# A change to a kernel

A Trainium2 kernel in Tile. Each change is traced through the code before it is run; then its result is given, and at the end why.

## The inputs

From the reference program:

~~~python
D_MODEL = 1024
BATCH = 1
SEQ = 256
DEPTH = 1
N_META = 16
DN_HEADS = 4
DN_HEAD_DIM = 128
DN_WIDTH = DN_HEADS * DN_HEAD_DIM
DN_CONV = 4
DN_CHUNK = 64
SB_HEADS = 8
SB_HEAD_DIM = 64
SB_WIDTH = SB_HEADS * SB_HEAD_DIM
SB_BLOCK = 128
N_BRANCH = 2
IN_COLS = 4 * DN_WIDTH + 2 * DN_HEADS + 3 * SB_WIDTH + N_BRANCH * D_MODEL
SPLIT_POINTS = [3 * DN_WIDTH, 4 * DN_WIDTH, 4 * DN_WIDTH + DN_HEADS, 4 * DN_WIDTH + 2 * DN_HEADS,
                4 * DN_WIDTH + 2 * DN_HEADS + 3 * SB_WIDTH]
COL_DN_V0 = 2 * DN_WIDTH
COL_SB_V0 = 4 * DN_WIDTH + 2 * DN_HEADS + 2 * SB_WIDTH
N_GROUPS = 4
EXPERTS_PER_GROUP = 8
TOP_K_IN_GROUP = 2
EXPERT_FF = 256
DEEPNORM_ALPHA = (2.0 * DEPTH) ** 0.25
DEEPNORM_BETA = (8.0 * DEPTH) ** -0.25
LN_EPS = 1e-5
RMS_EPS = 1e-6
kernel_name = "hybrid_gdn_stickbreak_hiermoe_block"
~~~

The reference program's inputs, by name, type and shape:

~~~text
x: float32 [1, 256, 1024]
meta_tokens: float32 [16, 1024]
ln_emb_g: float32 [1024]
ln_emb_b: float32 [1024]
w_in: float32 [1, 1024, 5640]
b_gate: float32 [1, 2, 1024]
dn_conv_w: float32 [1, 4, 1536]
dn_a_log: float32 [1, 4]
dn_dt_bias: float32 [1, 4]
dn_norm_g: float32 [1, 128]
w_branch_dn: float32 [1, 512, 1024]
w_branch_sb: float32 [1, 512, 1024]
w_out: float32 [1, 1024, 1024]
ln1_g: float32 [1, 1024]
ln1_b: float32 [1, 1024]
router_group_w: float32 [1, 1024, 4]
router_group_b: float32 [1, 4]
router_expert_w: float32 [1, 4, 1024, 8]
router_expert_b: float32 [1, 4, 8]
expert_w_gate: float32 [1, 4, 8, 1024, 256]
expert_w_up: float32 [1, 4, 8, 1024, 256]
expert_w_down: float32 [1, 4, 8, 256, 1024]
ln2_g: float32 [1, 1024]
ln2_b: float32 [1, 1024]
~~~

## The kernel

This version passes the check below. Parts that the changes do not touch are left out, as marked.

~~~python
from contextlib import ExitStack
import concourse.bass as bass
import concourse.tile as tile
from concourse import mybir
from concourse._compat import with_exitstack
F32 = mybir.dt.float32
F32R = mybir.dt.float32r
BF16 = mybir.dt.bfloat16
I32 = mybir.dt.int32
U32 = mybir.dt.uint32
AF = mybir.ActivationFunctionType
ALU = mybir.AluOpType
AX = mybir.AxisListType
PSUM = bass.MemoryType.PSUM
P = 128
D = 1024
KT = 8
NM = 16
NT = 256
L = NM + NT
HD = 4
HS = 8
NG = 4
EG = 8
NE = NG * EG
FF = 256
CAP = 64
QC = 32
NSLOT = 2 * NT
GU_EX, DN_EX = 4, 3
GU_EE, GU_MP = 2, 1
# ... lines 32 to 43 stand in the diff
NEG = -1.0e30
def f32(ap):
    return ap.bitcast(F32)
def bc(ap, shape):
    return ap.broadcast_to(shape)
def weave(fill, *chains):
    done = [0.0] * len(chains)
    live = [True] * len(chains)
    for _ in fill:
        for i, (g, n) in enumerate(chains):
            done[i] += n
            while live[i] and done[i] >= 1.0:
                done[i] -= 1.0
                live[i] = next(g, "end") != "end"
def drain(g):
    for _ in g:
        pass
@with_exitstack
def block_kernel(ctx: ExitStack, tc: tile.TileContext, io, out, dbg=None):
    nc = tc.nc
    V, A, G, T, S = nc.vector, nc.scalar, nc.gpsimd, nc.tensor, nc.sync
    ctx.enter_context(tc.manual_schedule(engines={mybir.EngineType.Pool}))
    A.preload_act_table_set("silu_and_others")
    const = ctx.enter_context(tc.tile_pool(name="const", bufs=1))
    psp_cm = tc.tile_pool(name="psp", bufs=1, space=PSUM)
    psp = psp_cm.__enter__()
    PB = {"acc": 2, "gd": 3, "sb": 3}
    def ps(tag, name):
        return psp.tile([P, 512], F32, tag=tag, bufs=PB[tag], name=name)
    def v4(t):
        return t.rearrange("p (h t) -> p h t", h=HD)
    late_cm = tc.tile_pool(name="late", bufs=1)
    lt = ctx.enter_context(late_cm)
    rg = ctx.enter_context(tc.tile_pool(name="rg", bufs=1, reuse_waits="tile"))
    br_cm = tc.tile_pool(name="br", bufs=1)
    br = br_cm.__enter__()
    ht_cm = tc.tile_pool(name="ht", bufs=1)
    ht = ht_cm.__enter__()
    pools = {"hx": ctx.enter_context(tc.tile_pool(name="hx", bufs=1, side="right", reuse_waits="tile"))}
    glp = ctx.enter_context(tc.tile_pool(name="glp", bufs=1, side="right", reuse_waits="tile"))
    x0_cm = tc.tile_pool(name="x0", bufs=1)
    x0 = x0_cm.__enter__()
    hx = pools["hx"].tile([P, 2048], F32, name="h1", tag="rd", bufs=1).rearrange("p (t d) -> p t d", t=2)
    xt = [hx[:, t, :] for t in range(2)]
    xm = x0.tile([NM, D], F32, name="xm")
    rows = x0.tile([P, P], F32, name="rows")
    S.dma_start(xm, io["meta_tokens"])
    S.dma_start(xt[0], io["x"][:P, :])
    A.dma_start(rows[0:8, :], io["ln_emb_g"].rearrange("(r p) -> r p", p=P))
    S.dma_start(xt[1], io["x"][P:, :])
    A.dma_start(rows[8:16, :], io["ln_emb_b"].rearrange("(r p) -> r p", p=P))
    A.dma_start(rows[16:64, :], io["dn_conv_w"].rearrange("j (r p) -> (j r) p", p=P))
    A.dma_start(rows[64:80, :], io["b_gate"].rearrange("j (r p) -> (j r) p", p=P))
    A.dma_start(rows[80:81, :], io["dn_norm_g"].rearrange("(r p) -> r p", p=P))
    NROW = 81
    RB = const.tile([56, 256], F32R, name="RB")
    lnr = ht.tile([56, 256], F32, name="lnr")
    lnh = ht.tile([56, 256], F32R, name="lnh")
    sel = const.tile([56, 24], F32R, name="sel")
    self_ = ht.tile([56, 24], F32, name="self_")
    asc = ht.tile([56, 1], F32, name="asc")
    wba = ht.tile([P, KT, 8], F32, name="wba")
    alog = ht.tile([P, HD], F32, name="alog")
    dtb = ht.tile([P, HD], F32, name="dtb")
    ident = const.tile([P, P], F32, name="ident")
    G.memset(ident, 0.0)
    G.affine_select(ident, ident, pattern=[[-1, P]], compare_op=ALU.not_equal, fill=1.0, base=0, channel_multiplier=1)
# ... lines 111 to 118 left out
    G.affine_select(le, le, pattern=[[1, P]], compare_op=ALU.is_ge, fill=0.0, base=0, channel_multiplier=-1)
    gt = ht.tile([P, P], F32, name="gt")
    G.memset(gt, 1.0)
    G.affine_select(gt, gt, pattern=[[-1, P]], compare_op=ALU.is_gt, fill=0.0, base=0, channel_multiplier=1)
    ones = ht.tile([P, P], F32, name="ones")
    G.memset(ones, 1.0)
    def same(t, b, n):
        t = t.rearrange("p (r j) -> p r j", j=b)
        G.affine_select(t, t, pattern=[[-b, n // b], [0, b]], compare_op=ALU.is_ge, fill=0.0, base=0, channel_multiplier=1)
        G.affine_select(t, t, pattern=[[b, n // b], [0, b]], compare_op=ALU.is_ge, fill=0.0, base=b - 1, channel_multiplier=-1)
# ... lines 129 to 139 left out
    def row_stats(st, n, name):
# ... lines 141 to 143 left out
        G.tensor_scalar(r[:n], mv[:n, 1:2], LN_EPS, None, op0=ALU.add)
# ... lines 145 to 157 left out
    T.transpose(ptr[:, :NROW], rows[:NROW, :], ident[:NROW, :NROW])
# ... lines 159 to 167 left out
    for k in range(KT):
        pt = ps("gd" if k % 2 else "sb", f"pt{k}")
        for xa, n, c0 in ((xt[0], P, NM), (xm, NM, 0), (xt[1], P, NM + P)):
            T.transpose(pt[:, c0:c0 + n], xa[:n, k * P:(k + 1) * P], ident[:n, :n])
# ... lines 172 to 175 left out
        else:
            V.tensor_scalar(hf, pt[:, :L], gcol(k), bcol(k), op0=ALU.mult, op1=ALU.add)
# ... lines 178 to 183 left out
    def load_split(src, name, pool=None, bufs=WB, sub=None):
# ... lines 185 to 189 left out
        S.dma_start(raw, src)
# ... lines 191 to 194 left out
        T.matmul(pt, lh, rh, start=first, stop=False)
        T.matmul(pt, lh, rl, start=False, stop=False)
        T.matmul(pt, ll, rh, start=False, stop=last)
    w_in = io["w_in"].rearrange("(k p) c -> p k c", p=P)
    todo, split = [], []
    def columns(c0, n, n0, use):
        todo.extend((c0 + j * P, n0, use, j) for j in range(n // P))
# ... lines 202 to 219 left out
    idb = const.tile([P, P], BF16, name="idb")
# ... lines 221 to 225 left out
    def masks():
        G.memset(hsel, 1.0)
        G.affine_select(hsel, hsel, pattern=[[-16, HD]], compare_op=ALU.is_ge, fill=0.0, base=0, channel_multiplier=1)
        G.affine_select(hsel, hsel, pattern=[[16, HD]], compare_op=ALU.is_ge, fill=0.0, base=15, channel_multiplier=-1)
        yield
        G.tensor_sub(lt_, le, ident)
        G.tensor_copy(ltb, lt_)
        G.tensor_sub(ltm, lem, ident[:64, :64])
        yield
        G.tensor_copy(idb, ident)
        G.tensor_scalar(negu, gt, NEG, None, op0=ALU.mult)
# ... lines 237 to 239 left out
        for b, m in off.items():
            v, o = (t.rearrange("p (r c j) -> p r c j", c=2, j=b // 2) for t in (m, ones))
            G.affine_select(v, o, pattern=[[b, P // b], [256, 2], [0, b // 2]], compare_op=ALU.is_ge, fill=0.0, base=b // 2 - 1 - 256, channel_multiplier=-1)
            if b < P:
                G.affine_select(v, v, pattern=[[-b, P // b], [0, 2], [0, b // 2]], compare_op=ALU.is_ge, fill=0.0, base=0, channel_multiplier=1)
# ... lines 245 to 247 left out
        G.affine_select(n2, n2, pattern=[[-1, P]], compare_op=ALU.not_equal, fill=1.0, base=0, channel_multiplier=1)
# ... lines 249 to 253 left out
    def conv_use(r):
        def use(pt, j):
            y = qkv[:, r + j, :]
            A.activation(y, pt[:, :L], AF.Identity, scale=ccol(3, r + j))
            for s in (1, 2, 3):
                V.scalar_tensor_tensor(y[:, s:], pt[:, :L - s], ccol(3 - s, r + j), y[:, s:], op0=ALU.mult, op1=ALU.add)
            A.activation(y, y, AF.Silu)
        return use
    zT = mx.tile([P, 4, NT], F32, name="zT")
# ... lines 263 to 265 left out
    odT = [br.tile([P, HD, NT], F32R, name=f"od{n}") for n in "hl"]
    sqT = mx.tile([P, 4, NT], F32, name="sqT")
# ... lines 268 to 272 left out
    osT = [br.tile([P, 4, NT], F32R, name=f"os{n}") for n in "hl"]
# ... lines 274 to 281 left out
    def sv_use(pt, j):
# ... lines 283 to 285 left out
        for i, (n, c0) in enumerate(((P, NM), (P, NM + P), (NM, 0))):
            T.transpose(pt2[:n, i * P:(i + 1) * P], t[:, c0:c0 + n], ident)
        cs = slice(j * P, (j + 1) * P)
        for i in range(2):
            A.copy(sv[i][:, cs], pt2[:, i * P:(i + 1) * P])
            A.copy(svm[i][32 * i:32 * i + NM, cs], pt2[:NM, 2 * P:3 * P])
    gate = br.tile([P, 16, NT], F32, name="gate")
# ... lines 293 to 314 left out
    baT = mx.tile([8, 64 + NT], F32, name="baT")
    A.copy(baT[:, 64:], pba[:8, NM:L])
    A.copy(baT[:, :64].rearrange("p (h t) -> p h t", h=HD), bc(pba[:8, None, :NM], [8, HD, NM]))
    pbt = ps("gd", "pbt")
    for c in range(2):
        T.transpose(pbt[:, c * 8:c * 8 + 8], baT[:, 64 + c * P:64 + (c + 1) * P], ident[:8, :8])
    T.transpose(pbt[:64, 16:24], baT[:, :64], ident[:8, :8])
# ... lines 322 to 327 left out
    V.tensor_add(aa[:, :8].rearrange("p (c h) -> p c h", c=2), pb2[:, :, 4:], bc(dtb[:, None, :], [P, 2, HD]))
# ... lines 329 to 331 left out
    V.tensor_mul(jm, jm, bc(hsel[:, None, :], [64, 2, HD]))
    V.tensor_reduce(bb[:64, 8:9], jm[:, 0, :], axis=AX.X, op=ALU.add)
    V.tensor_reduce(aa[:64, 8:9], jm[:, 1, :], axis=AX.X, op=ALU.add)
# ... lines 335 to 342 left out
    def gating():
# ... lines 344 to 346 left out
        V.tensor_copy(xin[:, 2, :8].rearrange("p (c h) -> p c h", c=2), bc(alog[:, None, :], [P, 2, HD]))
# ... lines 348 to 350 left out
        V.tensor_reduce(xin[:64, 2, 8:9], je, axis=AX.X, op=ALU.add)
# ... lines 352 to 363 left out
        for d in (15, 13, 11, 9, 7, 5, 3):
            V.scalar_tensor_tensor(poly, poly, 1.0 / d, z2, op0=ALU.add, op1=ALU.mult)
        V.scalar_tensor_tensor(poly, poly, 1.0, zz, op0=ALU.add, op1=ALU.mult)
        V.tensor_scalar_mul(poly, poly, 2.0)
        V.scalar_tensor_tensor(poly, aa, 0.0, poly, op0=ALU.max, op1=ALU.add)
# ... lines 369 to 377 left out
    def invert(n, nh, mtf, name, box):
        bufs = 1 if n == 64 else 2
        def pst(nm):
            return ps("gd", f"{nm}{name}")[:n, :nh * n].rearrange("p (h t) -> p h t", h=nh)
        def level(b):
            mb = mx.tile([n, nh, n], F32R, name=f"mb{b}{name}", tag=f"mb{n}", bufs=2 * bufs)
            G.tensor_tensor(mb, mtf, bc(off[b][:n, None, :n], [n, nh, n]), op=ALU.mult)
# ... lines 385 to 387 left out
        V.tensor_mul(pT, mtf, bc(n2[:n, None, :n], [n, nh, n]))
        p0 = pst("i0")
        for h in range(nh):
            T.transpose(p0[:, h, :], f32(pT[:, h, :]), ident[:n, :n])
# ... lines 392 to 417 left out
        V.tensor_sub(xo, bc(ident[:n, None, :n], [n, nh, n]), pe_)
# ... lines 419 to 428 left out
    def meta(box):
# ... lines 430 to 433 left out
        T.transpose(pk[:64, :P], kTm, ident)
# ... lines 435 to 446 left out
        V.tensor_scalar(coef4, hsel, coefm, None, op0=ALU.mult)
# ... lines 448 to 461 left out
        V.tensor_add(mtfm[:, 0, :], mtfm[:, 0, :], ident[:64, :64])
# ... lines 463 to 469 left out
        T.transpose(pv[:64, P:2 * P], vTm, ident)
# ... lines 471 to 481 left out
    def local(c, box):
        tok = slice(NM + c * P, NM + (c + 1) * P)
        Aall = mx.tile([P, HD, P], F32, name=f"Aall{c}", tag="gtmp", bufs=2)
        gc = gg[:, 4 * c:4 * c + 4]
        V.tensor_mul(Aall, bc(gt[:, None, :], [P, HD, P]), bc(gc[:, :, None], [P, HD, P]))
        pD = v4(ps("gd", f"pD{c}"))
        for h in range(HD):
            T.matmul(pD[:, h, :], Aall[:, h, :], le, start=True, stop=False)
            T.matmul(pD[:, h, :], idb, negu, start=False, stop=True)
# ... lines 491 to 493 left out
        V.tensor_mul(Es, E, bc(lt_[:, None, :], [P, HD, P]))
        yield
        pk = v4(ps("gd", f"pk{c}"))
        for h in range(HD):
            T.transpose(pk[:, h, :], kT(h)[:, tok], ident)
# ... lines 499 to 502 left out
        if c == 0:
            kd = mx.tile([P, HD, P], F32, name=f"kd{c}")
            V.tensor_mul(kd, pk, bc(esuf(c)[:, :, None], [P, HD, P]))
# ... lines 506 to 518 left out
        V.tensor_add(mtf, mtf, bc(ident[:, None, :], [P, HD, P]))
# ... lines 520 to 525 left out
        for h in range(HD):
            T.transpose(pq[:, h, :], qT(h)[:, tok], ident)
# ... lines 528 to 530 left out
        V.tensor_scalar(rq, rq, RMS_EPS, float(P), op0=ALU.add, op1=ALU.mult)
        G.tensor_tensor(rq, rq, mhalf, op=ALU.pow)
        yield
        pv = v4(ps("gd", f"pv{c}"))
        for h in range(HD):
            T.transpose(pv[:, h, :], vT(h)[:, tok], ident)
        vsc = mx.tile([P, HD, P], F32, name=f"vsc{c}", tag="vsc", bufs=2)
        V.tensor_mul(vsc, pv, bc(vs[:, :, None], [P, HD, P]))
# ... lines 539 to 544 left out
    def scan_state(c, st, box):
        kd, rq, s, tT, vsc, QL = box[0]
        St = st[-1]
        tok = slice(NM + c * P, NM + (c + 1) * P)
# ... lines 549 to 551 left out
        for h in range(HD):
            V.scalar_tensor_tensor(vsc[:, h, :], pkS[:, h, :], nedec[:, 4 * c + h:4 * c + h + 1], vsc[:, h, :], op0=ALU.mult, op1=ALU.add)
# ... lines 554 to 558 left out
        V.tensor_mul(vt, pvp, bc(s[:, :, None], [P, HD, P]))
# ... lines 560 to 566 left out
        if c == 0:
# ... lines 568 to 571 left out
            for h in range(HD):
                V.scalar_tensor_tensor(Sn[:, h, :], St[:, h, :], etot(c)[:, h:h + 1], pS[:, h, :], op0=ALU.mult, op1=ALU.add)
# ... lines 574 to 584 left out
        V.tensor_scalar(sso, sso, 1.0 / P, RMS_EPS, op0=ALU.mult, op1=ALU.add)
        G.tensor_tensor(sso, sso, mhalf, op=ALU.pow)
# ... lines 587 to 591 left out
        for h in range(HD):
            T.transpose(poT[:, h, :], o[:, h, :], ident)
        of = mx.tile([P, HD, P], F32, name=f"of{c}", tag="gtmp", bufs=2)
# ... lines 595 to 597 left out
        if dbg and "odT" in dbg:
            S.dma_start(dbg["odT"][:, :, c * P:(c + 1) * P], of)
        yield
    def both(a, b):
        live = [a, b]
# ... lines 603 to 615 left out
    def stick_breaking():
        for j in range(4):
            po = ps("sb", f"po{j}")
            for e in range(2):
                h = 2 * j + e
                r = slice(64 * e, 64 * e + 64)
                pz = ps("sb", f"pz{h}")
                for c, (c0, n) in enumerate(((0, N0), (N0, N1))):
                    T.matmul(pz[:, c0:c0 + n], sqT[r, j, c * P:(c + 1) * P], skT[r, j, :n], start=True, stop=False)
                    T.matmul(pz[:, c0 + n - P:c0 + n], idb, negm, start=False, stop=True)
# ... lines 626 to 629 left out
                for c0, n in ((0, N0), (N0, N1)):
                    k_ = kp[:, c0:c0 + n][:, ::-1]
                    V.tensor_tensor_scan(k_, k_, bc(one1, [P, n]), 1.0, op0=ALU.mult, op1=ALU.mult)
                    V.tensor_mul(sg[:, c0 + NM:c0 + n - 1], sg[:, c0 + NM:c0 + n - 1], kp[:, c0 + NM + 1:c0 + n])
# ... lines 634 to 638 left out
                for i, c0 in enumerate((NM, N0 + NM, N0 + NM + P)):
                    T.transpose(pw[:, i * P:(i + 1) * P], sg[:, c0:c0 + P], ident)
                T.transpose(pw[:64, 3 * P:4 * P], wm, ident)
# ... lines 642 to 645 left out
                hc = slice(64 * h, 64 * h + 64)
                T.matmul(po[r, :P], sv[0][:, hc], wT[:, 0, :], start=True, stop=False)
                T.matmul(po[r, :P], svm[0][:, hc], wTm, start=False, stop=True)
                T.matmul(po[r, P:NT], sv[0][:, hc], wT[:, 1, :], start=True, stop=False)
                T.matmul(po[r, P:NT], sv[1][:, hc], wT[:, 2, :], start=False, stop=False)
                T.matmul(po[r, P:NT], svm[1][:, hc], wTm, start=False, stop=True)
                yield
            osf = mx.tile([P, NT], F32, name=f"osf{j}", tag="osf", bufs=2)
            A.copy(osf, po[:, :NT])
            A.copy(osT[0][:, j, :], osf)
            V.tensor_sub(osT[1][:, j, :], osf, f32(osT[0][:, j, :]))
            if dbg and "osT" in dbg:
                S.dma_start(dbg["osT"][:, j, :], osf)
    def parameter_rows():
# ... lines 660 to 665 left out
        for i in (0, 32):
            G.affine_select(self_, self_, pattern=[[-1, 24]], compare_op=ALU.not_equal, fill=1.0, base=-i, channel_multiplier=1)
        for i, v in ((40, ALPHA), (32, 1.0), (8, ALPHA)):
            G.affine_select(asc, asc, pattern=[[0, 1]], compare_op=ALU.is_ge, fill=v, base=-i, channel_multiplier=1)
        for i, nm in enumerate(("ln1_g", "ln1_b", "ln2_g", "ln2_b", "ln_emb_g", "ln_emb_b")):
            for r in (0, 32):
                S.dma_start(lnr[r + 4 * i:r + 4 * i + 4, :], io[nm].rearrange("(n c) -> n c", n=4))
        V.tensor_scalar(lnr, lnr, asc, None, op0=ALU.mult)
# ... lines 674 to 677 left out
    def row(pt, i, n, start, stop):
        for q in range(2):
            c = 4 * i + 2 * n + q
            T.matmul(pt[:, q * NT:(q + 1) * NT], bc(sel[:, c:c + 1], [56, P]), RB, start=start, stop=stop)
# ... lines 682 to 689 left out
    S.dma_start(wr[:, :, :NG], io["router_group_w"].rearrange("(k p) c -> p k c", p=P))
    for g in range(NG):
        S.dma_start(wr[:, :, NG + g * EG:NG + (g + 1) * EG], io["router_expert_w"][g].rearrange("(k p) e -> p k e", p=P))
# ... lines 693 to 709 left out
    def load_gu(*es):
        for e in es:
            if e < NE:
                raw[e] = [unit("gu", f"gu{e}").rearrange("p (a k f) -> p a k f", a=2, k=KT), None]
                for a_, nm in enumerate(("expert_w_gate", "expert_w_up")):
                    S.dma_start(raw[e][0][:, a_], io[nm][e].rearrange("(p k) f -> p k f", k=KT))
    def load_dn(*es):
        for e in es:
            if e < NE:
                raw[e][1] = unit("rd", f"dn{e}").rearrange("p (r d) -> p r d", r=2)
                S.dma_start(raw[e][1], io["expert_w_down"][e].rearrange("(p r) d -> p r d", r=2))
# ... lines 721 to 723 left out
    mgT = [tl.tile([P, KT, NT], F32R, name=f"mg{n}") for n in "hl"]
# ... lines 725 to 737 left out
    S.dma_start(ln1r[:KT, :], io["ln1_g"].rearrange("(r p) -> r p", p=P))
    S.dma_start(ln1r[KT:, :], io["ln1_b"].rearrange("(r p) -> r p", p=P))
# ... lines 740 to 744 left out
    def router():
        S.dma_start(bias[:, :NG], io["router_group_b"].partition_broadcast(P))
        S.dma_start(bias[:, NG:], io["router_expert_b"].partition_broadcast(P))
        S.dma_start(g1, io["ln1_g"].rearrange("(p k) -> p k", k=KT))
        S.dma_start(b1, io["ln1_b"].rearrange("(p k) -> p k", k=KT))
        plc = ps("gd", "plc")
        T.transpose(plc[:, :2 * KT], ln1r, ident[:2 * KT, :2 * KT])
        ln1c = tl.tile([P, 2 * KT], F32, name="ln1c")
        A.copy(ln1c, plc[:, :2 * KT])
        for i, (o, c) in enumerate(((wrb, KT), (wr, 0))):
            G.tensor_tensor(o, wr, bc(ln1c[:, c:c + KT][:, :, None], [P, KT, NG + NE]), op=ALU.mult)
            V.tensor_reduce(wrk[:, i, :], o.rearrange("p k c -> p c k"), axis=AX.X, op=ALU.add)
        pws = ps("gd", "pws")[:, :2 * (NG + NE)].rearrange("p (i c) -> p i c", i=2)
        T.matmul(pws, bc(one1, [P, P]), wrk, start=True, stop=True)
        V.tensor_add(bias, bias, pws[:, 0, :])
        V.tensor_copy(wsum, pws[:, 1, :])
    def residual(n):
        for i, op in ((4, ALU.mult), (5, ALU.add)):
# ... lines 763 to 769 left out
    for f in range(0, KT, 2):
        ws = [(weights(f), odT), (weights(f + 1), osT)]
        for j in range(2):
            cs = slice(j * P, (j + 1) * P)
            pts = []
            for b, ((wh, wl), o_) in enumerate(ws):
                pt = ps("acc" if b else "sb", f"pbr{f + j}_{b}")
                for k in range(4):
                    mm3(pt[:, :NT], wh[:, k, cs], wl[:, k, cs], o_[0][:, k, :], o_[1][:, k, :], k == 0, k == 3)
                pts.append(pt)
            t0 = tl.tile([P, NT], F32, name=f"m0{f + j}", tag="m0", bufs=2)
            t1 = tl.tile([P, NT], F32, name=f"m1{f + j}", tag="m1", bufs=2)
            V.tensor_mul(t0, pts[0][:, :NT], gate[:, f + j, :])
            V.tensor_mul(t1, pts[1][:, :NT], gate[:, 8 + f + j, :])
            (G if f + j in POOL_ADD else V).tensor_tensor(t0, t0, t1, op=ALU.add)
# ... lines 785 to 791 left out
    xn_cm = tc.tile_pool(name="xn", bufs=1, reuse_waits="tile")
    xn = ctx.enter_context(xn_cm)
# ... lines 794 to 800 left out
    spill = nc.dram_tensor("spill", (NT, D), F32).ap()
    def logits_half(t, n):
        pt = ps("sb", f"h1T{t}{n}")
        for k in range(4):
            T.transpose(pt[:, k * P:(k + 1) * P], h1[t][:, (4 * n + k) * P:(4 * n + k + 1) * P], ident)
# ... lines 806 to 810 left out
    def logits(t, pool):
# ... lines 812 to 815 left out
        V.tensor_scalar(nmr, nmu, r, None, op0=ALU.mult)
        V.scalar_tensor_tensor(lg[:, t], wsum, nmu, plgs[t], op0=ALU.mult, op1=ALU.add)
        V.scalar_tensor_tensor(lg[:, t], lg[:, t], r, bias, op0=ALU.mult, op1=ALU.add)
        route(t)
        A.activation(h1[t], h1[t], AF.Identity, bias=nmr, scale=r)
        for l_, n in ((xnh, "h"), (xnl, "l")):
            l_.append(pool.tile([P, 1024], F32R, name=f"xn{n}{t}", tag=f"xn{t}{n}").rearrange("p (k q) -> p k q", k=KT))
        A.dma_start(spill[t * P:(t + 1) * P, :], h1[t])
        A.copy(xnh[t], hv[t])
        if t == 0:
            low(G, 0, slice(0, 4))
# ... lines 827 to 829 left out
    G.iota(desc, [[-1, EG]], base=EG, channel_multiplier=0, allow_small_or_imprecise_dtypes=True)
# ... lines 831 to 834 left out
    def gap(t):
# ... lines 836 to 838 left out
        V.tensor_reduce(dm[:, t, :], m0, axis=AX.X, op=ALU.add)
    def route(t):
# ... lines 841 to 844 left out
        d3 = bc(desc[:, None, :], [P, NG, EG])
        x3 = lambda m: bc(m[:, :, None], [P, NG, EG])
        V.tensor_reduce(gm[:, t, :], gl, axis=AX.X, op=ALU.max)
        a, b, og = s_("ga", NG), s_("gb", 1), s_("go", NG)
        V.scalar_tensor_tensor(a, gl, gm[:, t, :], desc[:, :NG], op0=ALU.is_equal, op1=ALU.mult)
        V.tensor_reduce(b, a, axis=AX.X, op=ALU.max)
        V.tensor_scalar(og, a, b, None, op0=ALU.is_equal)
        x, ms = el, []
        for i in range(2):
            m, a, b, o = s_(f"m{i}", NG), s_("a"), s_("b", NG), s_("o")
            V.tensor_reduce(m, x, axis=AX.X, op=ALU.max)
            V.tensor_tensor(v3(a), x, x3(m), op=ALU.is_equal)
            V.tensor_tensor(v3(a), v3(a), d3, op=ALU.mult)
            V.tensor_reduce(b, v3(a), axis=AX.X, op=ALU.max)
            V.tensor_tensor(v3(o), v3(a), x3(b), op=ALU.is_equal)
            V.tensor_tensor(v3(AA[:, i, t, :]), v3(o), x3(og), op=ALU.mult)
            ms.append(m)
            if i == 0:
                x = v3(s_("x"))
                V.scalar_tensor_tensor(x, v3(o), NEG, el, op0=ALU.mult, op1=ALU.add)
# ... lines 865 to 869 left out
    for n in range(2):
        pts = [ps("acc", f"pw{n}_{t}") for t in range(2)]
        ns = slice(n * 512, (n + 1) * 512)
        if n:
            ws = [weights(12)] + [load_split(*stream[13 + i], wo, 3, G if 13 + i in POOL_SUB else V) for i in range(3)]
            load_gu(0, 1, 2, 3)
            load_dn(0, 1, 2)
        steps = [(t, i) for t in range(2) for i in range(4)] if n else [(t, i) for i in range(4) for t in range(2)]
        for t, i in steps:
            wh, wl = ws[i] if n else weights(8 + i)
            ts_ = slice(t * P, (t + 1) * P)
            for k in range(2):
                kk = 2 * i + k
                mm3(pts[t], mgT[0][:, kk, ts_], mgT[1][:, kk, ts_], wh[:, k, :], wl[:, k, :], kk == 0, kk == KT - 1)
            if i == 3:
                V.scalar_tensor_tensor(h1[t][:, ns], h1[t][:, ns], ALPHA, pts[t], op0=ALU.mult, op1=ALU.add)
                V.bn_stats(st1[t][:, n, :], h1[t][:, ns])
                if n == 0:
                    logits_half(t, 0)
                elif t == 0:
                    logits(t, xn)
    wo_cm.__exit__(None, None, None)
    mo = ctx.enter_context(tc.tile_pool(name="mo", bufs=1, reuse_waits="tile"))
    rtm = f32(lt.tile([P, 1024], F32R, name="rtm", tag="wr0"))
    rtn = [0]
    def rt(name, *dims, n=P, dt=F32, at=None):
        size = 1
        for d in dims:
            size *= d
        words = (size + 1) // 2 if dt == BF16 else size
        if at is None:
            at = rtn[0]
            rtn[0] += words
        r = rtm[:n, at:at + words]
        if dt != F32:
            r = r.bitcast(dt)
        if len(dims) == 3:
            r = r.rearrange("p (a b c) -> p a b c", a=dims[0], b=dims[1])
        elif len(dims) == 2:
            r = r.rearrange("p (a b) -> p a b", a=dims[0])
        return r
    ms = tc.manual_schedule(engines={mybir.EngineType.PE, mybir.EngineType.Activation, mybir.EngineType.DVE})
    ms.__enter__()
    logits(1, xn)
    oneb = rt("oneb", P, dt=BF16)
    G.memset(oneb, 1.0)
    offs = rt("offs", 1 + NE)
    G.memset(offs[:, 0:1], 1.0)
    iot = rt("iot", NSLOT)
    G.iota(iot, [[1, NSLOT]], base=1, channel_multiplier=0, allow_small_or_imprecise_dtypes=True)
    tl_cm.__exit__(None, None, None)
    psp_cm.__exit__(None, None, None)
    pools["ee"] = ctx.enter_context(tc.tile_pool(name="ee", bufs=1, side="right", reuse_waits="tile"))
    load_dn(3)
    load_gu(4, 5)
    load_dn(4, 5)
    pools["mp"] = ctx.enter_context(tc.tile_pool(name="mp", bufs=1, reuse_waits="tile"))
    load_gu(6)
    psm = ctx.enter_context(tc.tile_pool(name="psm", bufs=1, space=PSUM, reuse_waits="tile"))
    def pm(tag, name):
        return psm.tile([P, 512], F32, tag=tag, bufs=2 if tag == "g" else 1, name=name)
    gl = lg[:, :, :NG]
    def warm_up(src, n, name):
        pwm = pm("g", name)
        for _ in range(n):
            T.matmul(pwm[:src.shape[1], :P], src, ident, start=True, stop=True)
    def r2(name, n=1):
        return rt(name, 2, n)
    pr = pm("y", "pr")
    T.matmul(pr[:, :NE], ltb, asb[:, 0, :], start=True, stop=True)
    T.matmul(pr[:, NE:2 * NE], oneb, asb[:, 0, :], start=True, stop=False)
    warm_up(lg.rearrange("p t c -> p (t c)"), NW1, "pwm1")
# ... lines 942 to 947 stand in the diff
    V.tensor_copy(rkc[:, :2, :].rearrange("p a e -> p (a e)"), pr[:, :2 * NE])
# ... lines 949 to 955 stand in the diff
    V.scalar_tensor_tensor(pos, rk, float(CAP), pos, op0=ALU.is_lt, op1=ALU.mult)
    at_q2 = rtn[0]
    q2, psel = rt("q2", 2, 2, NE), rt("psel", 2, 2)
    V.tensor_mul(q2, AA, bc(pos[:, None, :, :], [P, 2, 2, NE]))
    V.tensor_reduce(psel, q2, axis=AX.X, op=ALU.add)
    xp = ctx.enter_context(tc.tile_pool(name="xp", bufs=1, side="right", reuse_waits="tile"))
    XS = xp.tile([P, KT, NSLOT + CAP], F32, name="XS")
    S2 = lt.tile([P, 1024], F32R, name="S2", tag="wr1").rearrange("p (t s) -> p t s", t=2)
    S1 = [S2[:, t, :] for t in range(2)]
    px = {}
    def slot_map(c):
        cs_ = slice(c * NT, (c + 1) * NT)
        for t in range(2):
            s_ = S1[t][:, cs_]
            V.tensor_scalar(s_, iot[:, cs_], psel[:, 0, t:t + 1], None, op0=ALU.is_equal)
            V.scalar_tensor_tensor(s_, iot[:, cs_], psel[:, 1, t:t + 1], f32(s_), op0=ALU.is_equal, op1=ALU.add)
    def one_part(c, k, n, t):
        T.matmul(px[c, k], (xnh if n == "h" else xnl)[t][:, k, :], S1[t][:, c * NT:(c + 1) * NT],
                 start=n == "h" and t == 0, stop=n == "l" and t == 1)
    def gather(c, k, tag):
        pt = pm(tag, f"px{c}{k}").rearrange("p (k s) -> p k s", k=2)
        for i in range(2):
            px[c, k + i] = pt[:, i, :]
            for n in "hl":
                for t in range(2):
                    one_part(c, k + i, n, t)
    def affine(dst, src, k, eng):
        if eng is A:
            A.activation(dst, src, AF.Identity, bias=b1[:, k:k + 1], scale=g1[:, k:k + 1])
        else:
# ... lines 986 to 998 stand in the diff
        off_ = nc.values_load(offi[0:1, e:e + 1], engines=(et,), min_val=0, max_val=min(NSLOT, e * CAP)) if e else 0
        win = XS[:, :, bass.ds(off_ + part * w, w)] if e else XS[:, :, part * w:part * w + w]
        (A.copy if eng is A else V.tensor_copy)(xsd[u, part][:, :, w * i:w * i + w], win)
    slot_map(0)
    offi = mo.tile([1, NE], I32, name="offi")
    V.tensor_scalar_add(offi, offs[:1, :NE], -1.0)
# ... lines 1005 to 1014 stand in the diff
        for t in range(2):
            one_part(0, k, "h", t)
    for ks in (range(4), range(4, 8)):
        for t in range(2):
            for k in ks:
                one_part(0, k, "l", t)
    for k, eng in enumerate((A, A, A, V, A, V, V, V)):
        gathered(0, k, eng)
    for i in range(4):
        slots(0, i, V if i % 2 else A)
    slot_map(1)
    cmax = rt("cmax", 9, n=1)
    cmi = mo.tile([1, 9], I32, name="cmi")
    V.tensor_reduce(cmax[:, :8], cnt.rearrange("p (q c) -> p q c", c=4), axis=AX.X, op=ALU.max)
    V.tensor_reduce(cmax[:, 8:], cmax[:, :8], axis=AX.X, op=ALU.max)
    V.tensor_copy(cmi, cmax)
    def rest():
        for i in range(2):
            pt = pm("ty"[i], f"pg1s{i}")
            row(pt, 0, i, True, True)
            for t in range(2):
                x_ = h1[t][:, i * 512:(i + 1) * 512]
                V.tensor_tensor(x_, x_, pt, op=ALU.mult)
        gap(1)
        t0 = rt("mrk0", 2, NE, at=at_pos)
        V.scalar_tensor_tensor(t0, rk, 1.0, asb, op0=ALU.add, op1=ALU.mult)
        V.tensor_scalar_add(mrk, t0, -1.0)
        ge, gp = r2("ge", NG), r2("gp")
        V.tensor_sub(ge, gl, bc(gm, [P, 2, NG]))
        A.activation(ge, ge, AF.Sigmoid, scale=-1.0)
        ws_ = []
        for i in range(2):
            w_ = r2(f"w{i}")
            A.activation(w_, dm, AF.Sigmoid, scale=(1.0, -1.0)[i])
            ws_.append(w_)
        A.activation(r2("warmed"), dm, AF.Silu)
        for i in range(2):
            q, a = rt(f"qr{i}", 2, NE, at=at_q2 + 2 * NE * i), r2(f"rs{i}")
            V.scalar_tensor_tensor(q, rk, 1.0, AA[:, i], op0=ALU.add, op1=ALU.mult)
            V.tensor_reduce(a, q, axis=AX.X, op=ALU.add)
            for t in range(2):
                V.tensor_scalar(rhs[:, 2 * i + t, :], iot[:, :CAP], a[:, t, :], None, op0=ALU.is_equal)
        V.reciprocal(ge, ge)
        V.tensor_scalar_add(ge, ge, -1.0)
        V.tensor_reduce(gp, ge, axis=AX.X, op=ALU.add)
        V.reciprocal(gp, gp)
        for i, w_ in enumerate(ws_):
            V.tensor_mul(w_, w_, gp)
            V.tensor_mul(CW[i], AA[:, i], bc(w_, [P, 2, NE]))
        V.tensor_add(cov, CW[0], CW[1])
        V.scalar_tensor_tensor(cov, rk, float(CAP), cov, op0=ALU.is_ge, op1=ALU.mult)
    mrk = mo.tile([P, 2, NE], BF16, name="mrk")
# ... lines 1067 to 1073 stand in the diff
    two = lambda t: [t[:, i * NT:(i + 1) * NT] for i in range(2)]
    sct = two(lt.tile([P, 1024], F32R, name="sc", tag="wr2"))
# ... lines 1076 to 1083 stand in the diff
            for e, c in cols_of(u):
# ... lines 1085 to 1097 stand in the diff
        prk = pm("t", "prk")
        for t in range(2):
            T.matmul(prk[:NE, t * P:(t + 1) * P], mrk[:, t, :], idb, start=True, stop=True)
        A.copy(rkT, prk[:NE, :NT])
# ... lines 1102 to 1113 stand in the diff
        hv = gst[(u + part) % 2].rearrange("p (q r) -> p r q", r=2)
        pt = ptd.pop((u, part))
        for r in range(2):
# ... lines 1117 to 1129 stand in the diff
    def scatter(u, n, part=0, ts=(0, 1)):
# ... lines 1131 to 1137 stand in the diff
    def overflow(t, hT, ow):
        S.dma_start(ow[:, :1024], spill[t * P:(t + 1) * P, :])
        for k4 in range(2):
            pt = pm("g", f"opt{t}{k4}")
            for k in range(4):
                T.transpose(pt[:, k * P:(k + 1) * P], ow[:, :1024].rearrange("p (q k) -> p k q", k=KT)[:, 4 * k4 + k, :], ident)
            for k in range(4):
                affine(hT[:, 4 * k4 + k, :], pt[:, k * P:(k + 1) * P], 4 * k4 + k, V)
        with tc.For_i(0, NE, 1) as e:
            one = bass.ds(e, 1)
            V.tensor_copy(occ, cov[:, t, one])
            og = pm("g", f"og{t}")
            for k2 in range(0, KT, 2):
                ogu = ow[:, :1024].rearrange("p (i k f) -> p i k f", k=2, i=2)
                for i, nm in enumerate(("expert_w_gate", "expert_w_up")):
                    S.dma_start(ogu[:, i], io[nm][one].rearrange("o (p k) f -> p (o k) f", k=KT)[:, k2:k2 + 2, :])
                for k in range(2):
                    T.matmul(og, hT[:, k2 + k, :], ogu[:, :, k, :], start=k2 + k == 0, stop=k2 + k == KT - 1)
            oo = f32(xn.tile([P, 1024], F32R, name=f"oh{t}", tag="xn0h"))[:, :512]
            oh = oo[:, :FF]
            A.activation(oh, og[:, :FF], AF.Silu)
            V.scalar_tensor_tensor(oh, og[:, FF:], occ, oh, op0=ALU.mult, op1=ALU.mult)
            pt = pm("t", f"ot{t}")
            for r in range(2):
                T.transpose(pt[:, r * P:(r + 1) * P], oh.rearrange("p (q r) -> p r q", r=2)[:, r, :], ident)
            oT = oo[:, FF:].rearrange("p (a b) -> p a b", a=2)
            A.copy(oT.rearrange("p a b -> p (a b)"), pt[:, :NT])
            for n in range(2):
                cs_ = slice(n * 512, (n + 1) * 512)
                odn = ow[:, 1024:].rearrange("p (r d) -> p r d", r=2)
                S.dma_start(odn, io["expert_w_down"][one].rearrange("o (p r) d -> p (o r) d", r=2)[:, :, cs_])
# ... lines 1169 to 1204 stand in the diff
                gather(1, k, tag)
                for i in range(2):
                    gathered(1, k + i, A if k % 4 else V)
        most = nc.values_load(cmi[0:1, u:u + 1], engines=three, min_val=0, max_val=NT)
        with tc.If(most > QC):
            for i in range(4):
                slots(u, i, V if i % 2 else A, 1)
            gate_up(u, 1)
        if u == 0:
            rest()
        n1 = e0 + 7
        load_gu(*((n1, n1 + 1, n1 + 2, n1 + 3) if n1 + 4 < NE - 1 else (n1,)))
        if u == 0:
            for t in range(2):
                for n in range(2):
                    residual_add(n, t)
            load_dn(6)
            weigh()
            ranks()
        if n1 == NE - 1:
            load_dn(NE - 4, NE - 3, NE - 2)
# ... lines 1226 to 1250 stand in the diff
            ow = unit("rd", "ow")
            hT = f32(lt.tile([P, 1024], F32R, name="hT", tag="wr0").rearrange("p (k s) -> p k s", k=KT))
            for t_ in range(2):
                overflow(t_, hT, ow)
    g2b2 = []
    def second_rows():
        g2b2.extend(f32(lt.tile([P, 1024], F32R, name=f"{n}2s", tag=t)) for n, t in (("g", "wr0"), ("b", "wr1")))
        for i, n, tag in ((2, 0, "g"), (3, 0, "y"), (2, 1, "g"), (3, 1, "y")):
            pt = pm(tag, f"ln2{i}{n}")
            row(pt, i, n, True, True)
# ... lines 1261 to 1296 stand in the diff
    "dn_conv_w": (4, 1536), "dn_a_log": (HD,), "dn_dt_bias": (HD,), "dn_norm_g": (P,), "w_branch_dn": (512, D),
    "w_branch_sb": (512, D), "w_out": (D, D), "ln1_g": (D,), "ln1_b": (D,), "router_group_w": (D, NG),
    "router_group_b": (NG,), "router_expert_w": (NG, D, EG), "router_expert_b": (NE,),
    "expert_w_gate": (NE, D, FF), "expert_w_up": (NE, D, FF), "expert_w_down": (NE, FF, D), "ln2_g": (D,), "ln2_b": (D,),
}
def kernel(**inputs):
    import numpy as np
    import concourse.bacc as bacc
    from concourse.bass_utils import run_bass_kernel_spmd
    nc = bacc.Bacc("TRN2", target_bir_lowering=False, num_devices=1, dynamic_dma_scratch_size=1024)
    arrays, io = {}, {}
    for name, shape in _SHAPES.items():
        a = np.ascontiguousarray(np.asarray(inputs[name]).reshape(shape))
        arrays[name] = a
        io[name] = nc.dram_tensor(name, shape, mybir.dt.from_np(a.dtype), kind="ExternalInput").ap()
    out = nc.dram_tensor("out", (NT, D), F32, kind="ExternalOutput").ap()
    with tile.TileContext(nc) as tc:
        block_kernel(tc, io, out)
    r = run_bass_kernel_spmd(nc, [arrays], core_ids=[0])
    return r.results[0]["out"].reshape(1, NT, D)
~~~

## The check

Each version is built for the chip and then run in the instruction-level simulator with its race detector on. The run must end, and the outputs must be finite and agree with the reference within bounds. A version can fail by a data race, a semaphore race, a deadlock, NaN or inf, wrong values, a read of memory that it has not written, or a refusal by the build. The simulator fills memory that was never written with NaN and refuses most reads of bytes that still belong to an earlier tile. Tile gives a tile its slot at its first write; tiles of one tag take their slots in the order in which the code first writes them, while other ready work may be reordered; a deadlock over slots is found when the kernel is built. The race detector takes semaphore waits and drains, with what follows from them, as order. Queue order serves between TensorE's matmuls and transposes, except in the row-tile case below; on another engine it does not order a compute instruction's write after an earlier compute instruction's read, whatever the distance. It also counts as data races, when nothing orders them, two engines on one PSUM bank and 32-partition quadrant, reads included; two matmuls from different row tiles of one tiling mode into one bank and quadrant; and two Pool instructions in which different Q7 cores both read or both write the same 16 partitions, the cores being counted from each operand's start partition. A wait on an engine's compute instruction covers its earlier compute instructions. Most reads of SBUF or PSUM bytes last written under another tensor's name are refused, padding included.

## Change 1, to the kernel above

~~~diff
--- before.py
+++ after.py
@@ -32,12 +32,12 @@
 WB = 3
 WR = 3
 DVE_SUB = (6, 8, 10)
-NW1 = 6
+NW1 = 9
 POOL_SUB = (1, 3)
 POOL_ADD = ()
 RT_AT = 2
 XR_AT = (0, 6)
-NW2 = 4
+NW2 = 13
 LN_EPS = 1e-5
 RMS_EPS = 1e-6
 ALPHA = 2.0 ** 0.25
@@ -942,6 +942,7 @@
     T.matmul(pr[:, NE:2 * NE], ltb, asb[:, 1, :], start=False, stop=True)
     T.matmul(pr[:, 2 * NE:3 * NE], oneb, asb[:, 0, :], start=True, stop=False)
     T.matmul(pr[:, 2 * NE:3 * NE], oneb, asb[:, 1, :], start=False, stop=True)
+    warm_up(ident, NW2, "pwm2")
     rkc = rt("rkc", 3, NE)
     V.tensor_scalar_min(rkc[:, 2, :], pr[:, 2 * NE:3 * NE], float(CAP))
     V.tensor_tensor_scan(offs[:, 1:], bc(one1, [P, NE]), rkc[:, 2, :], 1.0, op0=ALU.mult, op1=ALU.add)
@@ -949,7 +950,6 @@
     rk = rkc[:, :2, :]
     cnt = rt("cnt", NE, n=1)
     A.copy(cnt, pr[:1, 2 * NE:3 * NE])
-    warm_up(rkc.rearrange("p a e -> p (a e)"), NW2, "pwm2")
     at_pos = rtn[0]
     pos = rt("pos", 2, NE)
     V.tensor_add(pos, rk, bc(offs[:, None, :NE], [P, 2, NE]))
@@ -986,13 +986,11 @@
             eng.tensor_scalar(dst, src, g1[:, k:k + 1], b1[:, k:k + 1], op0=ALU.mult, op1=ALU.add)
     def gathered(c, k, eng):
         affine(XS[:, k, c * NT:(c + 1) * NT], px[c, k], k, eng)
-    units = [(tuple(range(q, q + 4)), QC) for q in range(0, NE - 4, 4)]
+    units = [tuple(range(q, q + 4)) for q in range(0, NE, 4)]
     NQ = len(units)
-    units += [((2 * j, 2 * j + 1), CAP) for j in range(NE // 2 - 2, NE // 2)]
     xsd = {}
     def slots(u, i, eng, part=0):
-        es, w = units[u]
-        e = es[i]
+        e, w = units[u][i], QC
         if i == 0:
             xsd[u, part] = f32(lt.tile([P, 1024], F32R, name=f"xs{u}{part}", tag=f"wr{(u + part) % 2 if u + part else 2}").rearrange("p (k s) -> p k s", k=KT))
         et = mybir.EngineType.Activation if eng is A else mybir.EngineType.DVE
@@ -1005,10 +1003,10 @@
     low(V, 1, slice(0, 4))
     low(V, 0, slice(4, 8))
     low(V, 1, slice(4, 8))
-    smod = mo.tile([P, 3], F32, name="smod")
-    for w, c, b in ((CAP, 0, 0), (QC, 1, 0), (QC, 2, QC)):
-        for i in range(0, P, w):
-            G.iota(smod[i:i + w, c:c + 1], [[0, 1]], base=b, channel_multiplier=1, allow_small_or_imprecise_dtypes=True)
+    smod = mo.tile([P, 2], F32, name="smod")
+    for c in range(2):
+        for i in range(0, P, QC):
+            G.iota(smod[i:i + QC, c:c + 1], [[0, 1]], base=c * QC, channel_multiplier=1, allow_small_or_imprecise_dtypes=True)
     G.memset(XS[:, :, NSLOT:], 0.0)
     for k, tag in enumerate(("g", "g", "t", "y", "y00", "y01", "y10", "y11")):
         px[0, k] = pm(tag, f"px0{k}")[:, :NT]
@@ -1067,7 +1065,7 @@
     rkT = mo.tile([NE, NT], BF16, name="rkT")
     CW = [mo.tile([P, 2, NE], F32, name=f"cw{i}") for i in range(2)]
     cov = mo.tile([P, 2, NE], F32, name="cov")
-    cs = mo.tile([P, 2 * NQ + 2], F32, name="cs")
+    cs = mo.tile([P, 2 * NQ], F32, name="cs")
     rhs = glp.tile([P, 512], F32, name="rh", tag="gl", bufs=1)[:, :4 * CAP].rearrange("p (i s) -> p i s", i=4)
     hd = []
     occ = mo.tile([P, 1], F32, name="occ")
@@ -1076,8 +1074,7 @@
     gst = two(f32(xn.tile([P, 1024], F32R, name="gs", tag="xn1l")))
     pgd, pyd, ptd = {}, {}, {}
     def cols_of(u):
-        es, w = units[u]
-        return [(e, slice(w * i, w * i + w)) for i, e in enumerate(es)]
+        return [(e, slice(QC * i, QC * i + QC)) for i, e in enumerate(units[u])]
     def gate_up(u, part=0):
         pgd[u, part] = pm("g", f"pg{u}{part}")
         for k in range(KT):
@@ -1085,13 +1082,12 @@
                 T.matmul(pgd[u, part][c, :], xsd[u, part][:, k, c], raw[e][0][:, :, k, :], start=k == 0, stop=k == KT - 1)
     def weigh():
         pt = pm("y", "pcs")
-        for o, n_, e0, c0, w in ((0, NQ, 0, 0, QC), (NQ, NQ, 0, QC, QC), (2 * NQ, 2, NE - 4, 0, CAP)):
-            n = P // w
+        for o, c0 in ((0, 0), (NQ, QC)):
             for i in range(2):
                 for t in range(2):
-                    for c in range(n):
-                        T.matmul(pt[w * c:w * c + w, o:o + n_], rhs[:, 2 * i + t, c0:c0 + w], CW[i][:, t, e0 + c:e0 + c + n * n_ - n + 1:n], start=t + i == 0, stop=t + i == 2)
-        V.tensor_copy(cs, pt[:, :2 * NQ + 2])
+                    for c in range(4):
+                        T.matmul(pt[QC * c:QC * c + QC, o:o + NQ], rhs[:, 2 * i + t, c0:c0 + QC], CW[i][:, t, c::4], start=t + i == 0, stop=t + i == 2)
+        V.tensor_copy(cs, pt[:, :2 * NQ])
         both = glp.tile([P, 512], F32, name="hd", tag="gl", bufs=1).rearrange("p (i r s) -> p i r s", i=2, r=2)
         hd.extend(both[:, i] for i in range(2))
     def ranks():
@@ -1102,12 +1098,11 @@
     def scatter_map(u, part=0):
         pt = ptd[u, part] = pm("t", f"pt{u}{part}")
         for e, c in cols_of(u):
-            T.matmul(pt[c, NT:], bc(idb[:NE, e:e + 1], [NE, units[u][1]]), rkT, start=True, stop=True)
-        i = 0 if units[u][1] == CAP else 1 + part
-        V.tensor_scalar(sct[(u + part) % 2], pt[:, NT:], smod[:, i:i + 1], None, op0=ALU.is_equal)
+            T.matmul(pt[c, NT:], bc(idb[:NE, e:e + 1], [NE, QC]), rkT, start=True, stop=True)
+        V.tensor_scalar(sct[(u + part) % 2], pt[:, NT:], smod[:, part:part + 1], None, op0=ALU.is_equal)
     def activate(u, part=0):
         pg, gs = pgd.pop((u, part)), gst[(u + part) % 2]
-        i = u + part * NQ if units[u][1] == QC else NQ + u
+        i = u + part * NQ
         A.activation(gs, pg[:, :FF], AF.Silu)
         V.scalar_tensor_tensor(gs, pg[:, FF:], cs[:, i:i + 1], gs, op0=ALU.mult, op1=ALU.mult)
     def turn(u, part=0):
@@ -1117,13 +1112,13 @@
             T.transpose(pt[:, r * P:(r + 1) * P], hv[:, r, :], ident)
         A.copy(hd[(u + part) % 2], pt[:, :NT].rearrange("p (r s) -> p r s", r=2))
     yyn = [0]
-    def down(u, n, tag, part=0):
+    def down(u, n, tag, part=0, at=None):
         py = pm(tag, f"py{u}{n}{part}")
         for r in range(2):
             for e, c in cols_of(u):
                 T.matmul(py[c, :], hd[(u + part) % 2][:, r, c], raw[e][1][:, r, n * 512:(n + 1) * 512], start=r == 0, stop=r == 1)
-        yy = xn.tile([P, 1024], F32R, name=f"yy{u}{n}{part}", tag=("xn0h", "xn0l", "xn1h")[yyn[0] % 3]).rearrange("p (a b) -> p a b", a=2)
-        yyn[0] += 1
+        yy = xn.tile([P, 1024], F32R, name=f"yy{u}{n}{part}", tag=("xn0h", "xn0l", "xn1h")[yyn[0] % 3 if at is None else at]).rearrange("p (a b) -> p a b", a=2)
+        yyn[0] += at is None
         A.copy(yy[:, 0, :], py)
         V.tensor_sub(yy[:, 1, :], py, f32(yy[:, 0, :]))
         pyd[u, n, part] = yy
@@ -1131,7 +1126,7 @@
         yy = pyd[u, n, part]
         for t in ts:
             for p_ in range(2):
-                T.matmul(y[t][n], sct[(u + part) % 2][:, t * P:(t + 1) * P], yy[:, p_, :], start=False, stop=p_ == 1 and u == len(units) - 1)
+                T.matmul(y[t][n], sct[(u + part) % 2][:, t * P:(t + 1) * P], yy[:, p_, :], start=False, stop=p_ == 1 and part == 0 and u == NQ - 1)
     def residual_add(n, t):
         T.matmul(y[t][n], ident, h1[t][:, n * 512:(n + 1) * 512], start=True, stop=False)
         row(y[t][n], 1, n, False, False)
@@ -1169,36 +1164,12 @@
                 for r in range(2):
                     T.matmul(y[t][n], oT[:, r, :], odn[:, r, :], start=False, stop=False)
     y = [[pm(f"y{t}{n}", f"y{t}{n}") for n in range(2)] for t in range(2)]
-    NU = len(units)
     three = (mybir.EngineType.PE, mybir.EngineType.Activation, mybir.EngineType.DVE)
     def next_slots(u):
-        if u < NU:
-            for i in range(len(units[u][0])):
-                slots(u, i, V if i % 2 else A)
-    def pairs(a):
-        b = a + 1
-        gate_up(a)
-        next_slots(b)
-        scatter_map(a)
-        activate(a)
-        gate_up(b)
-        turn(a)
-        scatter_map(b)
-        activate(b)
-        turn(b)
-        overflow_all()
-        second_rows()
-        down(a, 0, "y")
-        down(a, 1, "g")
-        scatter(a, 0)
-        down(b, 0, "y")
-        scatter(a, 1)
-        down(b, 1, "g")
-        for t in range(2):
-            for n in range(2):
-                scatter(b, n, ts=(t,))
+        for i in range(4):
+            slots(u, i, V if i % 2 else A)
     def four(u):
-        e0 = units[u][0][0]
+        e0 = units[u][0]
         gate_up(u)
         if u == 0:
             for k, tag in ((0, "t"), (2, "y"), (4, "t"), (6, "y")):
@@ -1226,25 +1197,35 @@
         scatter_map(u)
         activate(u)
         turn(u)
-        next_slots(u + 1)
-        for n in range(2):
-            down(u, n, "yg"[n])
-        for n in range(2):
-            scatter(u, n)
-        with tc.If(most > QC):
-            scatter_map(u, 1)
-            activate(u, 1)
-            turn(u, 1)
+        if u + 1 < NQ:
+            next_slots(u + 1)
             for n in range(2):
-                down(u, n, "yg"[n], 1)
+                down(u, n, "yg"[n])
             for n in range(2):
-                scatter(u, n, 1)
+                scatter(u, n)
+            second(u, most)
+        else:
+            overflow_all()
+            second_rows()
+            for n in range(2):
+                down(u, n, "yg"[n])
+            second(u, most)
+            for n in range(2):
+                scatter(u, n)
         if n1 + 4 < NE - 1:
             load_dn(n1, n1 + 1, n1 + 2, n1 + 3)
         else:
             load_dn(n1)
             if n1 < NE - 1:
                 load_gu(NE - 4, NE - 3, NE - 2)
+    def second(u, most):
+        with tc.If(most > QC):
+            scatter_map(u, 1)
+            activate(u, 1)
+            turn(u, 1)
+            for n in range(2):
+                down(u, n, "yg"[n], 1, yyn[0] % 3)
+                scatter(u, n, 1)
     def overflow_all():
         most = nc.values_load(cmi[0:1, 8:9], min_val=0, max_val=NT)
         with tc.If(most > CAP):
@@ -1261,36 +1242,38 @@
             A.copy(g2b2[i - 2][:, n * 512:(n + 1) * 512], pt)
     for u in range(NQ):
         four(u)
-    pairs(NQ)
     g2, b2 = g2b2
     st2 = [const.tile([P, 2, 6], F32, name=f"st2{t}", tag="st", bufs=3) for t in range(2)]
     mv2, nm2, rs2, nr2 = (const.tile([P, 2, w], F32, name=f"{n}2") for n, w in (("mv", 2), ("nm", 1), ("rs", 1), ("nr", 1)))
     hx = unit("rd", "o").rearrange("p (t d) -> p t d", t=2)
     def quarter(t, n):
         return hx[:, t, :][:, n * 512:(n + 1) * 512], slice(n * 512, (n + 1) * 512)
-    for t in range(2):
-        for n in range(2):
+    def stt(t, n, step):
+        o, ns = quarter(t, n)
+        if step == 0:
+            V.scalar_tensor_tensor(o, y[t][n], nm2[:, t, :], g2[:, ns], op0=ALU.add, op1=ALU.mult)
+        else:
+            V.scalar_tensor_tensor(o, o, rs2[:, t, :], b2[:, ns], op0=ALU.mult, op1=ALU.add)
+            S.dma_start(out[t * P:(t + 1) * P, ns], o)
+    for n in range(2):
+        for t in range(2):
             V.bn_stats(st2[t][:, n, :], y[t][n])
+    for t in (1, 0):
         V.bn_aggr(mv2[:, t, :], st2[t])
         G.tensor_scalar(rs2[:, t, :], mv2[:, t, 1:2], LN_EPS, None, op0=ALU.add)
         G.tensor_tensor(rs2[:, t, :], rs2[:, t, :], mhalf[:, :1], op=ALU.pow)
         V.tensor_scalar_mul(nm2[:, t, :], mv2[:, t, 0:1], -1.0)
-        if t == 0:
-            for n in range(2):
-                o, ns = quarter(t, n)
-                V.scalar_tensor_tensor(o, y[t][n], nm2[:, t, :], g2[:, ns], op0=ALU.add, op1=ALU.mult)
-    V.tensor_mul(nr2[:, 1, :], nm2[:, 1, :], rs2[:, 1, :])
+    stt(0, 0, 0)
+    V.tensor_scalar(nr2[:, 1, :], nm2[:, 1, :], rs2[:, 1, :], None, op0=ALU.mult)
     o, ns = quarter(1, 1)
     A.activation(o, y[1][1], AF.Identity, bias=nr2[:, 1, :], scale=rs2[:, 1, :])
-    G.tensor_tensor(o, o, g2[:, ns], op=ALU.mult)
+    stt(0, 0, 1)
+    V.tensor_mul(o, o, g2[:, ns])
     G.tensor_tensor(o, o, b2[:, ns], op=ALU.add)
     A.dma_start(out[P:, ns], o)
-    for t, n in ((0, 0), (0, 1), (1, 0)):
-        o, ns = quarter(t, n)
-        if t:
-            V.scalar_tensor_tensor(o, y[t][n], nm2[:, t, :], g2[:, ns], op0=ALU.add, op1=ALU.mult)
-        V.scalar_tensor_tensor(o, o, rs2[:, t, :], b2[:, ns], op0=ALU.mult, op1=ALU.add)
-        S.dma_start(out[t * P:(t + 1) * P, ns], o)
+    for t, n in ((0, 1), (1, 0)):
+        for step in range(2):
+            stt(t, n, step)
     ms.__exit__(None, None, None)
 _SHAPES = {
     "x": (NT, D), "meta_tokens": (NM, D), "ln_emb_g": (D,), "ln_emb_b": (D,), "w_in": (D, 5640), "b_gate": (2, D),
~~~

### Trace

1. Hunks in order.
- a. NW1 6→9, NW2 4→13: warm-up matmul counts.
- b. `warm_up(ident, NW2, "pwm2")` moves before the reads of `pr`; PSUM tag g, 128 partitions, fp32.
- c. `units` becomes eight groups of four; NQ=8; `slots` always uses width QC.
- d. `smod` shrinks to two columns; Pool iota in 32-partition pieces.
- e. `cs` is [P,16]; `cols_of`, `weigh`, `scatter_map`, `activate` are re-indexed.
- f. `down` gains `at`, which fixes the yy tag without advancing `yyn`.
- g. `scatter` stop flag now needs part 0 and u = NQ-1.
- h. `pairs` is removed; `four(7)` runs `overflow_all`, `second_rows`, downs, `second`, then scatters; `second` interleaves down and scatter.
- i. The final layer norm is reordered through `stt`; one multiply moves from Pool to DVE.

2. Warm-up. `ident` is written by Pool at the start. The output `pwm[:128, :128]` lies in a tag g bank, apart from `pr` on tag y. The matmuls are full-array fp32 with start and stop, like the pwm1 ones beside them. Nothing reads the result. pwm1 and pwm2 fill the two g slots, and both are released once their matmuls end, before px00 and px01 need them.

3. Index arithmetic. `weigh`: `CW[i][:, t, c::4]` yields experts c, c+4, …, c+28, eight columns into `o:o+8`. Column u on partitions 32c.. is therefore expert 4u+c, which matches `cols_of(u)`. `activate` reads column u + 8·part, at most 15, inside [P,16].
Does the second group's start damage the first? Group o=0 has all 16 matmuls issued before o=8 begins. The Trainium skill, PSUM page, states that a starting matmul clears bits over bank and quadrant but leaves data alone, so columns 0..7 survive. `cs` copies exactly columns 0..15, all written.
`smod` column `part` holds 0..31 or 32..63 per quadrant, compared against ranks in `scatter_map`. Each iota writes one quadrant of one column; the pieces are disjoint. The window in `slots` for e=31, part 1 ends at most at 512+32+32 = 576 = NSLOT+CAP.

4. Weight loads with the loop now reaching u=7. n1 = 4u+7.
- u=0..4 (n1 up to 23): four gu and four dn each, and at u=0 also dn6.
- u=5 (n1=27): gu27 early; at the end dn27, then gu28..30.
- u=6 (n1=31): gu31, dn28..30 early; dn31 at the end.
- u=7 (n1=35): `load_gu(35)` and `load_dn(35)` fall to `if e < NE`, and `n1 < NE - 1` is false.
All of experts 28..31 are traced before `gate_up(7)`, and at u=7 `load_gu(35)` and `load_dn(35)` allocate nothing. The body of `unit` is left out. `ow` and the output `hx` are taken at the same point in the load order as before, `ow` with dn28..31 still to be read, so the count of live rd units at `overflow_all` is four plus `ow` in both versions.

5. The lt tags wr0/wr1 at u=7, each with one slot. `xsd[7,0]` uses wr1 and is written in `next_slots(7)` during four(6). It is last read by `gate_up(7)`. `xsd[7,1]` uses wr0, written and read inside the first If of four(7). `hT` (wr0) follows in the overflow If, then g2 on wr0 and b2 on wr1. Could a later read of an xs tile outlive g2/b2? `second` calls scatter_map, activate, turn, down and scatter, none of which reads `xsd`. The chain closes.

6. PSUM tag g, two slots, at u=7. A new situation arises: `pgd[7,1]` is written in the first If and read only by `activate(7,1)` in `second`, so it holds one slot across `overflow_all` and `second_rows`. In the old `pairs`, both slots were free there. The remaining slot serves, in order:
- opt t0 k4=0: transposes, then four affines.
- opt k4=1, then `og` inside the loop; the same again for t=1.
- ln2 rows (2,0) and (2,1), each copied out by ACT.
- py(7,1,0), read by the copy and the subtraction.
Each is fully read before the next is first written, and none waits on `pgd[7,1]`. One slot suffices. In `second`, activate releases `pgd[7,1]` before py(7,1,1) takes g. For u<7 the same pattern already held, since py(u,1,0) was allocated while `pgd[u,1]` was live. The new element is only that the held tile spans a loop with a back edge.

7. The yy tags. `yyn` now advances twice per unit. For u=0: xn0h, xn0l, then `at` = 2, xn1h. For u=7 `yyn` starts at 14: yy(7,0,0) takes 14%3=2, xn1h; yy(7,1,0) takes 15%3=0, xn0h; `at` = 16%3=1, xn0l. The two part-0 tiles remain live across `second(7)`, whose tiles use the third tag. Previous holder of xn0l: yy(6,1,0) at index 13, scattered in four(6). Inside `second`, n=0 down writes xn0l, scatter reads it, n=1 down rewrites it. The rewrite waits on PE's scatter, which precedes the n=1 matmuls in PE order and depends only on the n=0 copies. No cycle forms. The overflow tile `oo` on xn0h comes after yy(6,0,0) and before yy(7,1,0); `second(6)` used 14%3=2, free at that time. All first writes follow a finished reader.

8. Ping-pong halves at u=7. `sct[1]` (part 0) must survive `second`, which writes `sct[(7+1)%2]` = `sct[0]`; the final scatters read `sct[1]` intact. `hd[1]` and `gst[1]` are consumed before `second` writes index 0. Tag t: pt(7,0) ends at `turn(7)`, then `ot`, then pt(7,1). `cs` is written in `weigh` at u=0.

9. Accumulation into y. Starts come from `residual_add`. Overflow and part-1 matmuls add without stop; the last matmul per bank is scatter(7,n), p_=1, part 0, with stop set. Every y[t][n] receives exactly one stop, last in PE order. Addition order does not alter the sum beyond rounding. Experts 28..31 with counts above 32 are now covered by part 1, gated by `cmi[7]`, which is the maximum over counts 28..31.

10. Final norm, bank by bank. DVE runs bn_stats on all four banks, then aggregates t=1 and t=0. ACT reads y[1][1] once. Can it meet DVE on that bank? Its bias `nr2` comes from a DVE instruction issued after bn_stats of y11, and a wait on that instruction covers the earlier ones. DVE's later reads are y00, y01 and y10 only. `tensor_scalar` with `rs2[:,1,:]` as a [P,1] fp32 pointer is legal. Quarter (1,1): ACT writes, DVE multiplies, Pool adds b2 in SBUF, then the DMA; Pool touches no PSUM. Its earlier neighbours work on `rs2` on the same partitions. All four quarters are stored: (0,0), (1,1), (0,1), (1,0). Formula: (y−mean)·g·rs + b, unchanged. Tag st with three slots holds both st2 tiles; the tag's earlier tiles were read long before.

11. Weighing. No printed line gives a certain fault. The riskiest new state is `pgd[7,1]` holding one g bank across the overflow If and loop; it closes because every other g tile there is read out before the next is written. Next is the pair of yy tiles live across `second(7)`, closed by `yyn[0] % 3` selecting xn0l. The unseen `unit` slot counts leave some room for a build deadlock. The forecast is a pass.

Verdict before the run: it passes the check (chance of passing: 66 in 100).

### Result

The version deadlocked.

~~~text
DeadlockException: Deadlock detected!
Tile opt00_5905 (needed by I-5901, BassTileConditionalBlock from kernel.py::1231) is waiting for a slot of tag 'g' of pool 'psm' (bufs=2); only 1 of that tag's slots is held (by pg71_5843), but this control-flow block can't start until as many are free as its body uses.
If the tiles on a line above must be live at the same time, raise bufs= for their tag or give some of them another tag.
  line 1296, in kernel: with tile.TileContext(nc) as tc:
~~~

## Trying a fix

Line 1231 is `with tc.If(most > CAP)` in `overflow_all`; line 1296 is only the closing context. The block's body takes its g tiles, `opt`{t}{k4} and `og`{t}, from a tag with `bufs=2`, and it starts only when both slots are free. `pg71` holds one: in `four(7)` the first If writes it through `gate_up(u, 1)`, and only `activate(7, 1)` in `second`, after `overflow_all`, reads it. Step 6 saw this tile but let the body reuse one slot. The change's `overflow_all()` in the else branch set it off. The repair tried here enters the block with no g tile live. The start of `four(7)` supplies that: `second(6)` has read `pg61` and `pg70` is unwritten. After `second(7)`, `yy710` would still hold xn0h, which `oo` needs. The other Ifs take one g tile each.

~~~diff
--- before.py
+++ after.py
@@ -1171,4 +1171,6 @@
     def four(u):
         e0 = units[u][0]
+        if u == NQ - 1:
+            overflow_all()
         gate_up(u)
         if u == 0:
@@ -1206,5 +1208,4 @@
             second(u, most)
         else:
-            overflow_all()
             second_rows()
             for n in range(2):
~~~

Both g slots are free on entry. On wr0 the order becomes `xs60`, `hT`, `xs71`, g2, each read out before the next; xn0h passes from `yy600` to `oo` to `yy710`. `ow` still follows dn31 in the rd order, and the stops in `scatter(7)` stay last. `second_rows` runs with one g slot, but outside a block. Risks left are the unseen body of `unit` and a later fault, in `second(7)` or the norm, hidden by this deadlock. Chance of passing: 77 in 100.

The patched version passed the check.

The run confirms that the g slot held across the overflow block was the fault, and that no second one is left in the patched version for this check; the patched version was not run on a chip. The patch cures the fault. It gives up the change's placement of the overflow block after `turn(7)`, and `gate_up(7)` and what follows it in `four(7)` now come behind it. Unit 7's first If could instead follow `overflow_all()`, before `second_rows()`; no run tested that.

## Why change 1 failed

The deciding rule comes from the message: where the held slots belong to tiles that the block does not itself use, as here, a control-flow block cannot start until as many slots of a tag are free as its body uses, so reuse one after another inside the body does not help a block that has not started. In the earlier kernel, `pairs` called `overflow_all()` after `activate(b)`, with both part-0 pg tiles read and no part 1 pending.

On a chip. The build stops while the instructions are being ordered, so no program exists and nothing reaches a chip.

The trace in hindsight. Step 6 found the held tile, then closed with "Each is fully read before the next is first written, and none waits on `pgd[7,1]`. One slot suffices." It treated the tiles inside `overflow_all` as straight-line code taking slots one at a time, and assumed without checking that a conditional block allocates that way. The printed body of `with tc.If(most > CAP):` takes six g tiles in turn from the tag's two slots, and the held tile's reader lies beyond the block; that called for a deadlock forecast.

Its precedent is true but does not carry over: py(u,1,0) is indeed allocated while `pgd[u,1]` is live, but outside any If, so it shows nothing about a block that starts with a slot held. "The new element is only that the held tile spans a loop" missed the If entry.

Step 11 ranked this state riskiest, yet repeated step 6's closure. It left room for a build deadlock only in the unseen `unit` slot counts, although the lines that decide this one are printed.

To carry over. When a control-flow block such as a `tc.If` stands between the write of a tile and a later read of it, and its body uses no tile of that tag written before the block, count the slots of that tile's tag that the block's body uses, at most `bufs`, against those free at its entry. Serial reuse inside the body does not settle it.
